# Encoder layer with grouped-query attention, windowed pooling and routed experts

A Trainium2 kernel in raw Bass, and a series of changes to it. Each change is traced through the code, then its result is given.

Five engine programs run the layer in stages that `stage_end` separates by counting `stage_over`. The attention stage loops over four slots; the two 512-column K turns that fill a half fit `SEQ` = 1024, so `GT` is 8, `NSTEP` 32 and `NQB` 16. `steps` unrolls the first and last slot around a hardware loop, and semaphores pass scores, exponentials, transposes and values between the tensor, scalar and vector engines. One PSUM buffer, `ps_m`, carries the key and query transposes, the `add` turns and the `back` turns; `turn_no` numbers those after the six `first_turns`; each turn but number 0 waits on `m_free` before it is written, and each waits on `m_full` before it is read. The `back` turns put odd-head blocks, now paired with the even head, into `mix_at`, which the next stage reads in `mix_hi`.

## The inputs

The reference program's inputs, by name, type and shape:

~~~text
x_prompt: float32 [1, 1024, 1024]
x_sample: float32 [1, 1024, 1024]
ln_in_g: float32 [1024]
ln_in_b: float32 [1024]
w_in: float32 [1, 1024, 1280]
q_norm_g: float32 [1, 64]
k_norm_g: float32 [1, 64]
w_pool: float32 [1, 4, 128, 128]
pool_scale: float32 [1, 512]
w_out: float32 [1, 1024, 1024]
ln1_g: float32 [1, 1024]
ln1_b: float32 [1, 1024]
w_router: float32 [1, 1024, 16]
w_gate: float32 [1, 16, 1024, 2048]
w_up: float32 [1, 16, 1024, 2048]
w_down: float32 [1, 16, 2048, 1024]
ln2_g: float32 [1, 1024]
ln2_b: float32 [1, 1024]
~~~

## The kernel

This version passes the check below. Parts that the changes do not touch are left out, as marked.

~~~python
import numpy as np
from contextlib import ExitStack
import concourse.bass as bass
from concourse import mybir
def encoder_layer(nc, x, ln_in_g, ln_in_b, w_in, qk_gain, w_pool, pool_scale, w_out, ln1_g, ln1_b, w_router,
                  w_gate, w_up, w_down, ln2_g, ln2_b, rope_cos, rope_sin, pool_edge, eye, out):
    f32, f32r, u32 = mybir.dt.float32, mybir.dt.float32r, mybir.dt.uint32
    ALU, ACT, AX = mybir.AluOpType, mybir.ActivationFunctionType, mybir.AxisListType
    P = 128
    TOK, D = x.shape
    GROUPS = 2
    SEQ = TOK // GROUPS
    KD = D // P
    HD = 64
    HEADS, KVH = 8, 2
    AW, KVW = HEADS * HD, KVH * HD
    QKW = AW + KVW
    QKVW = AW + 2 * KVW
    PW = w_in.shape[1] - QKVW
    WINDOWS = (2, 4, 8, 16)
    PAD = max(WINDOWS) // 2
    NW = len(WINDOWS)
    E, _, F = w_gate.shape
    KF = F // P
    CAP = 2 * SEQ // E
    LN_EPS, RMS_EPS, ALPHA = 1e-5, 1e-6, 2.0 ** 0.25
    TILES = TOK // P
    GT = SEQ // P
    def dram(name, shape, dt=f32):
        return nc.dram_tensor(name, shape, dt, kind="Internal").ap()
    xln_d = dram("xln_d", (TOK, D))
    KVC = AW // KVH + 2 * HD
# ... lines 33 to 39 left out
    with ctx:
        def sem(name):
            return ctx.enter_context(nc.semaphore(name))
        def alloc(stack):
            return lambda name, shape, dt=f32: stack.enter_context(nc.sbuf_tensor(name, shape, dt))
        def palloc(stack):
            return lambda name, shape, dt=f32: stack.enter_context(nc.psum_tensor(name, shape, dt))
        def at(eng, value):
            return value if isinstance(value, int) else eng.snap(value)
        def steps(eng, n, body):
            body(0, True, False)
            with eng.Fori(1, n - 1) as i:
                body(i, False, False)
            body(n - 1, False, True)
# ... lines 54 to 65 left out
        PAIRS = TILES // 2
        win_h = sb("win_h", [P, KD, w_in.shape[1]], f32r)
        win_l = sb("win_l", [P, KD, w_in.shape[1]], f32r)
        RAW = 4
# ... lines 70 to 91 left out
        SLOTS = KVH * GROUPS
        QH = HEADS // KVH
        QC = QH * HD
        PAIR_H = QH // 2
# ... lines 96 to 99 left out
        QB = 2 * P
        NQB = QH * SEQ // QB
# ... lines 102 to 134 left out
        KM = w_out.shape[0] // P
# ... lines 136 to 162 left out
        RING = 4
        CHUNK = KD * 2 * P
# ... lines 165 to 178 left out
        GOFF = 32
        ROWS = GOFF + E
# ... lines 181 to 206 left out
        FR = 4
# ... lines 208 to 218 left out
        NCHUNK = 2 * KF // 2 + KF // 2
        NUP = KF
        def used(e, c):
            if c < NUP:
                return gu_done, KF * e + 2 * (c // 2) + 2
            return dn_done, (KF // 2) * e + (c - NUP) + 1
        stage_over = sem("stage_over")
        ident_ready = sem("ident_ready")
        b_const, q_in, k_in, v_in = sem("b_const"), sem("q_in"), sem("k_in"), sem("v_in")
        k_hi, k_split, v_hi, v_split = sem("k_hi"), sem("k_split"), sem("v_hi"), sem("v_split")
        q_split = sem("q_split")
        s_done, max_ready, exp_ready, t_done = sem("s_done"), sem("max_ready"), sem("exp_ready"), sem("t_done")
        pt_hi, pt_lo, pv_done, o_ready = sem("pt_hi"), sem("pt_lo"), sem("pv_done"), sem("o_ready")
        m_full, m_free = sem("m_full"), sem("m_free")
        u_in, m_ready, pm_done, pl_ready = sem("u_in"), sem("m_ready"), sem("pm_done"), sem("pl_ready")
        pool_self = sem("pool_self")
        def stage_end(eng, n):
            eng.drain().then_inc(stage_over, 1)
            eng.wait_ge(stage_over, 5 * n)
        NSTEP = QH * GT
        k_turn_at = {6: (0, 0), 8: (0, 1), 22: (1, 0), 24: (1, 1)}
        q_turn_at = {3: 0, 5: 1}
        def before_step(t, last):
            found = []
            if t in k_turn_at and not last:
                found.append(("K", *k_turn_at[t]))
            if t < NSTEP and t % GT in q_turn_at and not (last and t // GT + 1 == QH):
                found.append(("Q", (t // GT + 1) % QH, q_turn_at[t % GT]))
            return found
        def after_step(t, start):
            pv = t // 2 - 1 if t % 2 == 0 else None
            add = (t - 3) // 2 if t % 2 == 1 else None
            back = (t - 4) // 2 if t % 2 == 0 else None
            if back is not None and (back // (NQB // QH)) % 2 == 0:
                back = None
            return tuple(None if b is not None and (b < 0 and start or b >= NQB) else b for b in (pv, add, back))
        def turns_of(last):
            found = []
            for t in range(NSTEP + (3 if last else 0)):
                found += before_step(t, last)
                _, add, back = after_step(t, False)
                found += [("add", add)] if add is not None else []
                found += [("back", back)] if back is not None else []
            return {what: n for n, what in enumerate(found)}
        turn_mid, turn_last = turns_of(False), turns_of(True)
        TURNS = len(turn_mid)
        first_turns = [("K", 0, 0), ("K", 0, 1), ("K", 1, 0), ("K", 1, 1), ("Q", 0, 0), ("Q", 0, 1)]
        TURN0 = len(first_turns) - 3
        def turn_no(s, last, what):
            return TURNS * s + TURN0 + (turn_last if last else turn_mid)[what]
        def q_turn(s, first, last, h):
            if h == 0:
                return len(first_turns) - 1 if first else turn_no(s - 1, False, ("Q", 0, 1))
            return turn_no(s, last, ("Q", h, 1))
        const_in = sem("const_in")
        x_in = [sem(f"x_in{i}") for i in range(2)]
        win_in = [sem(f"win_in{i}") for i in range(RAW)]
        win_hi, win_lo = sem("win_hi"), sem("win_lo")
        var_ready, sd_ready, xln_ready = sem("var_ready"), sem("sd_ready"), sem("xln_ready")
        xln_st = [sem(f"xln_st{i}") for i in range(2)]
        xt_done, xt_hi, xt_lo = sem("xt_done"), sem("xt_hi"), sem("xt_lo")
        q_done, kv_done, u_done = sem("q_done"), sem("kv_done"), sem("u_done")
        ss_ready, rms_sd = sem("ss_ready"), sem("rms_sd")
        qn_ready, v_ready, roped = sem("qn_ready"), sem("v_ready"), sem("roped")
        u_ready = sem("u_ready")
        q_st = [sem(f"q_st{i}") for i in range(2)]
        k_st = [sem(f"k_st{i}") for i in range(2)]
        v_st = [sem(f"v_st{i}") for i in range(2)]
        u_st = [sem(f"u_st{i}") for i in range(2)]
        eps_set = sem("eps_set")
        stage_a_read = sem("stage_a_read")
        block = ctx.enter_context(nc.Block())
        @block.sync
        def _(sp):
            sp.dma_start(xin[:, 0, :], x[0:P, :]).then_inc(x_in[0], 16)
            sp.dma_start(xin[:, 1, :], x[P:2 * P, :]).then_inc(x_in[1], 16)
            for dst, src in ((ident[:, :], eye), (gain_b[:, 0, :], ln_in_g), (gain_b[:, 1, :], ln_in_b),
                             (cos_t[:, :, :], rope_cos.rearrange("(t p) c -> p t c", p=P)),
# ... lines 297 to 306 left out
            def stage_a(b, first, last_b):
                for hf in range(2):
                    j = 2 * b + hf
                    rows = [bass.ds(at(sp, j * (2 * P) + k * P), P) for k in range(4)] if not (last_b and hf == 1) else \
                        [bass.ds(j * (2 * P) + k * P, P) for k in range(2)]
                    for tt in range(2):
                        sp.wait_ge(xln_ready, 2 * j + tt + 1)
# ... lines 314 to 338 left out
            def load_k(s, first):
                rows = bass.ds(at(sp, s * SEQ), SEQ)
                if not first:
                    sp.wait_ge(k_split, 2 * s)
                sp.dma_start(k_raw[:, :, :], k_d[rows, :].rearrange("(t p) c -> p t c", p=P)).then_inc(k_in, 16)
            def load_v(s, first):
                rows = bass.ds(at(sp, s * SEQ), SEQ)
                if not first:
                    sp.wait_ge(v_split, s)
                sp.dma_start(v_raw[:, :, :], v_d[rows, :].rearrange("(t p) c -> p t c", p=P)).then_inc(v_in, 16)
            def load_q(s, first):
                rows = bass.ds(at(sp, s * SEQ), SEQ)
                if not first:
                    sp.wait_ge(q_split, QH * s)
                sp.dma_start(q_raw[:, :, :], q_d[rows, :].rearrange("(t p) c -> p t c", p=P)).then_inc(q_in, 16)
            load_k(0, True)
            load_q(0, True)
            load_v(0, True)
            def stage_b(s, first, last_s):
                if not last_s:
                    load_k(s + 1, False)
                    load_v(s + 1, False)
                    load_q(s + 1, False)
# ... lines 362 to 372 left out
            def stage_c(b, first, last_b):
                rows = [bass.ds(at(sp, (2 * b + k) * P), P) for k in range(2 if last_b else 4)]
                for sl in range(2):
                    i = 2 * b + sl
                    if not last_b:
                        sp.wait_ge(r_ready, 2 * i + 2)
                        sp.dma_start(res[:, sl, :], xln_d[rows[2 + sl], :]).then_inc(res_in[sl], 16)
                    sp.wait_ge(h_ready, i + 1)
                    sp.dma_start(h_d[rows[sl], :], hid[:, sl, :]).then_inc(h_st[sl], 16)
                    sp.wait_ge(acc_ready, i + 1)
                    sp.dma_start(acc_d[rows[sl], :], acc[:, sl, :]).then_inc(acc_st[sl], 16)
# ... lines 384 to 388 left out
            def stage_e(e, first, last_e):
                ex = bass.ds(e, 1)
                for c in range(NCHUNK):
# ... lines 392 to 394 left out
                    if c < NUP:
                        w = (w_gate, w_up)[c % 2]
                        src = w[ex, :, (c // 2) * 2 * P:(c // 2 + 1) * 2 * P].rearrange("o (k p) f -> p (o k) f", p=P)
                        dst = dst.rearrange("p (k f) -> p k f", k=KD)
                    else:
                        m = c - NUP
                        src = w_down[ex, m * 2 * P:(m + 1) * 2 * P, :].rearrange("o (k p) d -> p (o k) d", p=P)
# ... lines 402 to 409 left out
            def stage_f(b, first, last_b):
                rows = [bass.ds(at(sp, (FR * b + k) * P), P) for k in range(FR if last_b else 2 * FR)]
                for k in range(FR):
                    sp.wait_ge(f_ready, FR * b + k + 1)
                    sp.dma_start(out[rows[k], :], y_out[:, k, :]).then_inc(y_st[k], 16)
                    if not last_b:
                        sp.dma_start(y_raw[:, k, :], acc_d[rows[FR + k], :]).then_inc(y_in[k], 16)
            steps(sp, TILES // FR, stage_f)
            for k in range(FR):
                sp.wait_ge(y_st[k], 16 * TILES // FR)
        @block.tensor
        def _(pe):
            def stage_a(b, first, last_b):
                for hf in range(2):
                    j = 2 * b + hf
                    start = first and hf == 0
                    for tt in range(2):
# ... lines 427 to 433 left out
                        for k in range(KD):
                            last = nc.tensor.transpose(ps_xt[tt][:, k, :], xln[:, tt, k * P:(k + 1) * P], ident[:, :])
                        last.then_inc(xt_done, 1)
                    for tt in range(2):
# ... lines 438 to 440 left out
                        for ps, c0, c1, done in ((ps_q, 0, AW, q_done), (ps_kv, AW, QKVW, kv_done)):
# ... lines 442 to 444 left out
                            for k in range(KD):
# ... lines 446 to 449 left out
                                for n, (a, w) in enumerate(((xt_h, win_h), (xt_h, win_l), (xt_l, win_h))):
                                    last = nc.tensor.matmul(ps[:, 0:c1 - c0], a[:, hf, k, t], w[:, k, c0:c1],
                                                            start=k == 0 and n == 0, stop=k == KD - 1 and n == 2)
                            last.then_inc(done, 1)
                    for cp in range(2):
                        if not start:
                            pe.wait_ge(u_ready, 2 * j - 1 + cp)
                        for c in range(2):
                            c0 = QKVW + (2 * cp + c) * P
                            for k in range(KD):
                                for n, (w, a) in enumerate(((win_h, xt_h), (win_h, xt_l), (win_l, xt_h))):
                                    last = nc.tensor.matmul(ps_u[cp][:, c, :], w[:, k, c0:c0 + P], a[:, hf, k, :],
                                                            start=k == 0 and n == 0, stop=k == KD - 1 and n == 2)
                        last.then_inc(u_done, 1)
            steps(pe, PAIRS // 2, stage_a)
            stage_end(pe, 1)
            pe.wait_ge(b_const, 80)
            pe.wait_ge(ident_ready, 1)
            def through_m(number, what, s):
                if what[0] == "K":
                    _, lo, r = what
                    src = (kd_h, kd_l)[lo]
                    pe.wait_ge(k_split, 2 * s + 2)
                else:
                    _, h, r = what
                    src = q_hl[:, h % 2, :, :]
                    pe.wait_ge(q_split, QH * s + h + 1)
                if not isinstance(number, int) or number > 0:
                    pe.wait_ge(m_free, number)
                for c in range(4):
                    last = nc.tensor.transpose(ps_m[:, c, :].bitcast(f32r), src[:, 4 * r + c, :], ident_r[:, :])
                last.then_inc(m_full, 1)
            def scores(s, t, kt_at, early, q_number):
                h = t // GT
                keys = [bass.ds(at(pe, kt_at + c * 512), 512) for c in range(SEQ // 512)]
                if t % GT == 0:
                    pe.wait_ge(m_free, q_number + 1)
                if not early:
                    pe.wait_ge(exp_ready, NSTEP * s + t - 1)
                q = qt_hl[:, h % 2, (t % GT) * P:(t % GT + 1) * P]
                for c in range(SEQ // 512):
                    cols = slice(c * 512, (c + 1) * 512)
                    nc.tensor.matmul(ps_s[t % 2][:, cols], q, kt_h[:, keys[c]], start=True, stop=False)
                    last = nc.tensor.matmul(ps_s[t % 2][:, cols], q, kt_l[:, keys[c]], start=False, stop=True)
                last.then_inc(s_done, 1)
            for n, what in enumerate(first_turns):
                through_m(n, what, 0)
            scores(0, 0, 0, True, q_turn(0, True, False, 0))
            scores(0, 1, 0, True, None)
            def stage_b(s, first, last_s):
                here = at(pe, (s % 2) * SEQ)
                there = at(pe, ((s + 1) % 2) * SEQ)
                def m_turn(what):
                    pe.wait_ge(m_free, turn_no(s, last_s, what))
                def transposes(t):
                    pe.wait_ge(exp_ready, NSTEP * s + t + 1)
                    for r in range(2):
                        if not (first and t == 0):
                            pe.wait_ge(pt_lo, 2 * (NSTEP * s + t) + r - 1)
                        for c in range(4):
                            k = 4 * r + c
                            last = nc.tensor.transpose(ps_t[r][:, c, :], prob[:, t % 2, k * P:(k + 1) * P], ident[:, :])
                        last.then_inc(t_done, 1)
                def values(b):
                    pe.wait_ge(pt_lo, 2 * (NSTEP * s + 2 * b + 2))
                    if b == 0:
                        pe.wait_ge(v_split, s + 1)
                    if not (first and b == 0):
                        pe.wait_ge(o_ready, NQB * s + b)
                    for k in range(GT):
                        for n, pt in enumerate((pt_h, pt_l)):
                            last = nc.tensor.matmul(ps_pv[:, 0:QB], v_hl[:, k, :], pt[:, b % 2, k, :],
                                                    start=k == 0 and n == 0, stop=k == GT - 1 and n == 1)
                    last.then_inc(pv_done, 1)
                def add_halves(b):
                    pe.wait_ge(o_ready, NQB * s + b + 1)
                    m_turn(("add", b))
                    for c in range(2):
                        last = nc.tensor.matmul(ps_m[:, c, 0:HD], o_hl[:, b % 2, c * P:(c + 1) * P], ident2[:, :],
                                                start=True, stop=True)
                    last.then_inc(m_full, 1)
                def back(b):
                    m_turn(("back", b))
                    for c in range(2):
                        i = (2 * b + c) % GT
                        last = nc.tensor.transpose(ps_m[:, c, :], at_tok[:, i, :], ident[:, :])
                    last.then_inc(m_full, 1)
                for t in range(NSTEP + (3 if last_s else 0)):
                    if t < NSTEP:
                        if t + 2 < NSTEP:
                            scores(s, t + 2, here, False, q_turn(s, first, last_s, (t + 2) // GT))
                        elif not last_s:
                            scores(s + 1, t + 2 - NSTEP, there, False, q_turn(s + 1, False, None, 0))
                        for what in before_step(t, last_s):
                            ahead = what[0] == "K" or what[1] == 0
                            through_m(turn_no(s, last_s, what), what, s + 1 if ahead else s)
                        transposes(t)
                    pv, add, bk = after_step(t, first)
                    if pv is not None:
                        values(pv)
                    if add is not None:
                        add_halves(add)
                    if bk is not None:
                        back(bk)
            steps(pe, SLOTS, stage_b)
            for n in range(GROUPS * NW):
# ... lines 556 to 559 left out
                for c in range(SEQ // 512):
                    last = nc.tensor.matmul(ps_s[n % 2][:, c * 512:(c + 1) * 512], wp_sb[:, w, :],
                                            mix_pl[:, w, g * SEQ + c * 512:g * SEQ + (c + 1) * 512], start=True, stop=True)
                last.then_inc(pm_done, 1)
            stage_end(pe, 2)
            pe.wait_ge(c_const, 48)
            def out_proj(i, sl, c, start, first_tile):
# ... lines 567 to 570 left out
                for k in range(KM):
                    if first_tile and c == 0:
                        pe.wait_ge(wo_lo, k + 1)
                    cols = slice(c * 512, (c + 1) * 512)
                    for n, (a, w) in enumerate(((mx_h, wo_h), (mx_h, wo_l), (mx_l, wo_h))):
                        last = nc.tensor.matmul(ps_o[sl][:, cols], a[:, sl, k, :], w[:, k, cols],
                                                start=k == 0 and n == 0, stop=k == KM - 1 and n == 2)
                last.then_inc(o_done, 1)
            def h_transposes(i, sl, start):
                pe.wait_ge(h_ready, i + 1)
                if not start:
                    pe.wait_ge(ht_ready, i)
                for k in range(KD):
                    last = nc.tensor.transpose(ps_ht[:, k, :], hid[:, sl, k * P:(k + 1) * P], ident[:, :])
                last.then_inc(ht_done, 1)
            def router(i, start):
                pe.wait_ge(ht_ready, i + 1)
                if not start:
                    pe.wait_ge(l_ready, i)
                for k in range(KD):
                    last = nc.tensor.matmul(ps_l[:, 0:E], ht[:, k, :], wr_sb[:, k, :], start=k == 0, stop=k == KD - 1)
                last.then_inc(l_done, 1)
            def stage_c(b, first):
                for sl in range(2):
                    i = 2 * b + sl
                    out_proj(i, sl, 0, first, first and sl == 0)
                    if not first:
                        router(i - 2, first)
                    out_proj(i, sl, 1, first, first and sl == 0)
                    if not (first and sl == 0):
                        h_transposes(i - 1, 1 - sl, first)
# ... lines 602 to 618 left out
            nc.tensor.transpose(ps_x[:, 0, 0:ROWS], top_v[:, :], ident[0:ROWS, 0:ROWS])
            nc.tensor.transpose(ps_x[:, 1, 0:ROWS], top_f[:, :], ident[0:ROWS, 0:ROWS]).then_inc(d_step, 1)
            pe.wait_ge(top_ready, 2)
            XR = GROUPS * KD // 4
            def x_round(e, n, start):
                g, r = divmod(n, KD // 4)
                pe.wait_ge(x_in_g[g], 16 * (e + 1))
                if not start:
                    pe.wait_ge(x_lo, XR * e + n)
                for c in range(4):
                    k = 4 * r + c
                    last = nc.tensor.transpose(ps_x[:, c, :], xg[:, g, k * P:(k + 1) * P], ident[:, :])
                last.then_inc(xt_d, 1)
# ... lines 632 to 672 left out
        def _(act):
            act.wait_ge(eps_set, 1)
            def ln_in_sd(j):
                for tt in range(2):
                    act.wait_ge(var_ready, 2 * j + tt + 1)
                    nc.scalar.activation(sd[:, tt, :], mv[:, tt, 1:2], ACT.Sqrt, bias=eps[:, 0:1]).then_inc(sd_ready, 1)
            def stage_a(b, first, last_b):
                for hf in range(2):
# ... lines 681 to 703 left out
                    if not (last_b and hf == 1):
                        ln_in_sd(j + 1)
                    row = at(act, j * (2 * P))
                    for cp in range(2):
                        act.wait_ge(u_done, 2 * j + cp + 1)
# ... lines 709 to 711 left out
                    act.wait_ge(u_ready, 2 * j + 2)
                    act.dma_start(ut_d[:, :, bass.ds(row, 2 * P)].rearrange("w p t -> p w t"),
                                  ust[:, hf, :, :]).then_inc(u_st[hf], 16)
            ln_in_sd(0)
# ... lines 716 to 721 left out
            def k_hi_copy(s):
                act.wait_ge(k_in, 16 * s + 16)
                for d in range(2):
                    last = nc.scalar.activation(kd_h[:, :, d * HD:(d + 1) * HD], k_raw[:, :, :], ACT.Copy)
                last.then_inc(k_hi, 1)
            def v_hi_copy(s, first):
                act.wait_ge(v_in, 16 * s + 16)
                if not first:
                    act.wait_ge(pv_done, NQB * s)
                nc.scalar.activation(v_hl[:, :, 0:HD], v_raw[:, :, :], ACT.Copy).then_inc(v_hi, 1)
            def from_m(number, what, kt_at):
                act.wait_ge(m_full, number + 1)
                src = ps_m[:, :, :].rearrange("p c t -> p (c t)")
                if what[0] == "K":
                    _, lo, r = what
                    nc.scalar.activation((kt_h, kt_l)[lo][:, bass.ds(kt_at + r * 512, 512)], src, ACT.Copy).then_inc(m_free, 1)
                else:
                    _, h, r = what
                    last = nc.scalar.activation(qt_hl[:, h % 2, r * 512:(r + 1) * 512], src, ACT.Copy, scale=HD ** -0.5)
                    last.then_inc(m_free, 1)
            def exp(s, t, early):
                act.wait_ge(max_ready, NSTEP * s + t + 1)
                if not early:
                    act.wait_ge(t_done, 2 * (NSTEP * s + t - 1))
                i = t % (2 * GT)
                nc.scalar.activation(prob[:, t % 2, :], ps_s[t % 2][:, :], ACT.Exp, bias=nmax[:, t % 2:t % 2 + 1],
                                     accum_out=rsum[:, i:i + 1]).then_inc(exp_ready, 1)
            k_hi_copy(0)
            for n, what in enumerate(first_turns):
                from_m(n, what, 0)
            v_hi_copy(0, True)
            exp(0, 0, True)
            exp(0, 1, True)
            def stage_b(s, first, last_s):
                def hi(t):
                    b = t // 2
                    for r in range(2):
                        act.wait_ge(t_done, 2 * (NSTEP * s + t) + r + 1)
                        if t % 2 == 0 and r == 0 and not (first and b < 2):
                            act.wait_ge(pv_done, NQB * s + b - 1)
                        nc.scalar.activation(pt_h[:, b % 2, 4 * r:4 * r + 4, (t % 2) * P:(t % 2 + 1) * P],
                                             ps_t[r][:, :, :], ACT.Copy).then_inc(pt_hi, 1)
                there = at(act, ((s + 1) % 2) * SEQ)
                col = at(act, s * SEQ + (s // 2) * (2 * SEQ))
                col_before = 0 if first else at(act, s * SEQ - SEQ + ((s - 1) // 2) * (2 * SEQ))
                mix = mix_at.rearrange("p v j t -> p (v j t)")
                for t in range(NSTEP + (3 if last_s else 0)):
                    if t < NSTEP:
                        for what in before_step(t, last_s):
                            from_m(turn_no(s, last_s, what), what, there)
                        hi(t)
                        if t + 2 < NSTEP:
                            exp(s, t + 2, False)
                        elif not last_s:
                            exp(s + 1, t + 2 - NSTEP, False)
                        if t == 3 and not last_s:
                            k_hi_copy(s + 1)
                    pv, add, bk = after_step(t, first)
                    if pv is not None:
                        act.wait_ge(pv_done, NQB * s + pv + 1)
                        nc.scalar.activation(o_hl[:, pv % 2, :], ps_pv[:, 0:QB], ACT.Copy).then_inc(o_ready, 1)
                        if pv == -1:
                            v_hi_copy(s, False)
                    if bk is not None:
                        act.wait_ge(m_full, turn_no(s, last_s, ("back", bk)) + 1)
                        pair, qb = divmod(bk % NQB, GT)
                        off = pair * TOK + (qb % (GT // 2)) * QB
                        nc.scalar.activation(mix[:, bass.ds((col if bk >= 0 else col_before) + off, QB)],
                                             ps_m[:, 0:2, :].rearrange("p c t -> p (c t)"), ACT.Copy).then_inc(m_free, 1)
            steps(act, SLOTS, stage_b)
            for n in range(GROUPS * NW):
                g, w = divmod(n, NW)
                act.wait_ge(pm_done, n + 1)
                act.wait_ge(b_const, 80)
                nc.scalar.activation(mix_pl[:, w, g * SEQ:(g + 1) * SEQ], ps_s[n % 2][:, :], ACT.Identity,
                                     scale=psc[:, w:w + 1]).then_inc(pl_ready, 1)
            stage_end(act, 2)
            def mix_hi(i, sl, start):
                if not start:
                    act.wait_ge(o_done, 2 * i - 2)
                cols = bass.ds(at(act, i * P), P)
                nc.scalar.activation(mx_h[:, sl, 0:NW, :], mix_at.rearrange("p v j t -> p (v j) t")[:, :, cols], ACT.Copy)
                nc.scalar.activation(mx_h[:, sl, NW:KM, :], mix_pl[:, :, cols], ACT.Copy).then_inc(mx_hi, 1)
            mix_hi(0, 0, True)
            for k in range(KM):
                act.wait_ge(wo_in[k % 2], 16 * (k // 2 + 1))
                nc.scalar.activation(wo_h[:, k, :], wo_raw[:, k % 2, :], ACT.Copy).then_inc(wo_hi, 1)
            def logit_copy(i):
                act.wait_ge(l_done, i + 1)
                nc.scalar.activation(logits[:, bass.ds(i, 1), :], ps_l[:, 0:E].unsqueeze(1), ACT.Copy).then_inc(l_ready, 1)
            def ht_copy(i, start):
                act.wait_ge(ht_done, i + 1)
                if not start:
                    act.wait_ge(l_done, i)
                nc.scalar.activation(ht[:, :, :], ps_ht[:, :, :], ACT.Copy).then_inc(ht_ready, 1)
            def stage_c(b, first, last_b):
                for sl in range(2):
                    i = 2 * b + sl
                    if not (last_b and sl == 1):
                        mix_hi(i + 1, 1 - sl, first and sl == 0)
                    if not first:
                        logit_copy(i - 2)
                    if not (first and sl == 0):
                        ht_copy(i - 1, first)
                    act.wait_ge(c_var, i + 1)
                    nc.scalar.activation(sd[:, sl, :], mv[:, sl, 1:2], ACT.Sqrt, bias=eps[:, 0:1]).then_inc(c_sd, 1)
# ... lines 828 to 832 left out
            def w_hi_copy(e, c, start):
                act.wait_ge(w_dma[c % RING], 16 * ((NCHUNK // RING) * e + c // RING + 1))
                if not start:
                    act.wait_ge(*(used(e, c - RING) if c >= RING else used(e - 1, NCHUNK + c - RING)))
                nc.scalar.activation(w_h[:, c % RING, :], w_raw[:, c % RING, :], ACT.Copy).then_inc(w_hi, 1)
            act.wait_ge(d_exp, 1)
            nc.scalar.activation(logits[:, :, :], logits[:, :, :], ACT.Exp).then_inc(d_exp, 1)
            for c in range(RING):
                w_hi_copy(0, c, True)
            XR = GROUPS * KD // 4
            def x_hi_copy(e, n):
                g, r = divmod(n, KD // 4)
                act.wait_ge(xt_d, XR * e + n + 1)
                nc.scalar.activation(x_h[:, 4 * r:4 * r + 4, g * CAP:(g + 1) * CAP], ps_x[:, :, :], ACT.Copy).then_inc(x_hi, 1)
            for n in range(XR):
                x_hi_copy(0, n)
            def stage_e(e, first, last_e):
# ... lines 850 to 866 left out
                for g in range(GROUPS):
                    if not first:
                        act.wait_ge(scat[g], 16 * e)
                    nc.scalar.activation(ysb[:, g, :], ps_y[g][:, :], ACT.Identity,
                                         scale=gate_w8[:, bass.ds(e + g * GOFF, 1)]).then_inc(y_ready, 1)
            steps(act, E, stage_e)
            stage_end(act, 4)
            def stage_f(b, first, last_b):
                for k in range(FR):
                    act.wait_ge(f_var, FR * b + k + 1)
                    nc.scalar.activation(fsd[:, k, :], fmv[:, k, 1:2], ACT.Sqrt, bias=eps[:, 0:1]).then_inc(f_sd, 1)
            steps(act, TILES // FR, stage_f)
        @block.vector
        def _(dve):
# ... lines 881 to 884 left out
            def split_w(k):
                dve.wait_ge(win_hi, k + 1)
                nc.vector.tensor_tensor(win_l[:, k, :], win_raw[:, k % RAW, :], win_h[:, k, :].bitcast(f32),
                                        ALU.subtract).then_inc(win_lo, 1)
            def ln_in_stats(j):
                for tt in range(2):
                    dve.wait_ge(x_in[tt], 16 * j + 16)
                    for c in range(2):
                        nc.vector.bn_stats(bst[:, tt, c, :], xin[:, tt, c * 512:(c + 1) * 512])
                    dve.drain()
                    nc.vector.bn_aggr(mv[:, tt, :], bst[:, tt, :, :]).then_inc(var_ready, 1)
            def ln_in_apply(j, start):
                for tt in range(2):
# ... lines 898 to 905 left out
                    nc.vector.scalar_tensor_tensor(xln[:, tt, :], xln[:, tt, :], rs[:, tt, :], gain_b[:, 1, :],
                                                   ALU.mult, ALU.add).then_inc(xln_ready, 1)
            def stage_a(b, first, last_b):
                for hf in range(2):
# ... lines 910 to 916 left out
                    for tt in range(2):
                        i = 2 * j + tt
                        H = HEADS + KVH
# ... lines 920 to 942 left out
            def k_lo_sub(s):
                dve.wait_ge(k_hi, s + 1)
                for d in range(2):
                    nc.vector.tensor_tensor(kd_l[:, :, d * HD:(d + 1) * HD], k_raw[:, :, :],
                                            kd_h[:, :, d * HD:(d + 1) * HD].bitcast(f32), ALU.subtract).then_inc(k_split, 1)
            def v_lo_sub(s):
                dve.wait_ge(v_hi, s + 1)
                nc.vector.tensor_tensor(v_hl[:, :, HD:2 * HD], v_raw[:, :, :], v_hl[:, :, 0:HD].bitcast(f32),
                                        ALU.subtract).then_inc(v_split, 1)
            def row_max(s, t):
                dve.wait_ge(s_done, NSTEP * s + t + 1)
                nc.vector.reduce_max(nmax[:, t % 2:t % 2 + 1], ps_s[t % 2][:, :], axis=AX.X,
                                     negate=True).then_inc(max_ready, 1)
            k_lo_sub(0)
            row_max(0, 0)
            row_max(0, 1)
            v_lo_sub(0)
            def stage_b(s, first, last_s):
                def lo(t):
                    b = t // 2
                    for r in range(2):
                        dve.wait_ge(pt_hi, 2 * (NSTEP * s + t) + r + 1)
                        cols = slice((t % 2) * P, (t % 2 + 1) * P)
                        nc.vector.tensor_tensor(pt_l[:, b % 2, 4 * r:4 * r + 4, cols], ps_t[r][:, :, :],
                                                pt_h[:, b % 2, 4 * r:4 * r + 4, cols].bitcast(f32), ALU.subtract).then_inc(pt_lo, 1)
                for t in range(NSTEP + (3 if last_s else 0)):
                    if t < NSTEP:
                        if t + 2 < NSTEP:
                            row_max(s, t + 2)
                        elif not last_s:
                            row_max(s + 1, t + 2 - NSTEP)
                        lo(t)
                        if t == 1 and not first:
                            v_lo_sub(s)
                        if t == 4 and not last_s:
                            k_lo_sub(s + 1)
                    _, add, _ = after_step(t, first)
                    if add is not None:
                        h, i = (add % NQB) // (GT // 2), (2 * add) % GT
                        j = (2 * add) % (2 * GT)
                        nc.vector.reciprocal(rinv[:, j:j + 2], rsum[:, j:j + 2])
                        dve.drain()
                        dve.wait_ge(m_full, turn_no(s, last_s, ("add", add)) + 1)
                        nc.vector.tensor_tensor(at_tok[:, i:i + 2, (h % 2) * HD:(h % 2 + 1) * HD], ps_m[:, 0:2, 0:HD],
                                                rinv[:, j:j + 2].unsqueeze(2).to_broadcast([P, 2, HD]),
                                                ALU.mult).then_inc(m_free, 1)
            steps(dve, SLOTS, stage_b)
            stage_end(dve, 2)
            def mix_lo(i, sl):
                cols = bass.ds(at(dve, i * P), P)
                dve.wait_ge(mx_hi, i + 1)
                nc.vector.tensor_tensor(mx_l[:, sl, 0:NW, :], mix_at.rearrange("p v j t -> p (v j) t")[:, :, cols],
                                        mx_h[:, sl, 0:NW, :].bitcast(f32), ALU.subtract)
                nc.vector.tensor_tensor(mx_l[:, sl, NW:KM, :], mix_pl[:, :, cols],
                                        mx_h[:, sl, NW:KM, :].bitcast(f32), ALU.subtract).then_inc(mx_lo, 1)
# ... lines 998 to 1003 left out
            def stage_c(b, first, last_b):
                for sl in range(2):
# ... lines 1006 to 1013 left out
                    for c in range(2):
                        cols = slice(c * 512, (c + 1) * 512)
                        dve.wait_ge(o_done, 2 * i + c + 1)
                        nc.vector.scalar_tensor_tensor(hid[:, sl, cols], res[:, sl, cols], ALPHA, ps_o[sl][:, cols],
                                                       ALU.mult, ALU.add).then_inc(r_ready, 1)
                        dve.wait_ge(r_ready, 2 * i + c + 1)
                        nc.vector.bn_stats(bst[:, sl, c, :], hid[:, sl, cols])
# ... lines 1021 to 1027 left out
                    nc.vector.scalar_tensor_tensor(hid[:, sl, :], hid[:, sl, :], rs[:, sl, :], gain_b[:, 1, :],
                                                   ALU.mult, ALU.add).then_inc(h_ready, 1)
            steps(dve, TILES // 2, stage_c)
            stage_end(dve, 3)
# ... lines 1032 to 1046 left out
            def w_lo_sub(e, c):
                dve.wait_ge(w_hi, NCHUNK * e + c + 1)
                nc.vector.tensor_tensor(w_l[:, c % RING, :], w_raw[:, c % RING, :], w_h[:, c % RING, :].bitcast(f32),
                                        ALU.subtract).then_inc(w_lo, 1)
# ... lines 1051 to 1060 left out
            dve.drain()
            nc.vector.tensor_scalar(top_f[GOFF:ROWS, :], top_f[GOFF:ROWS, :], float(SEQ), None, ALU.add).then_inc(top_ready, 1)
            dve.wait_ge(d_step, 2)
            nc.vector.tensor_copy(gate_w8[:, :], ps_x[:, 0, 0:ROWS])
# ... lines 1065 to 1067 left out
            XR = GROUPS * KD // 4
            def x_lo_sub(e, n):
                g, r = divmod(n, KD // 4)
                dve.wait_ge(x_hi, XR * e + n + 1)
                dst = (slice(None), slice(4 * r, 4 * r + 4), slice(g * CAP, (g + 1) * CAP))
                nc.vector.tensor_tensor(x_l[dst], ps_x[:, :, :], x_h[dst].bitcast(f32), ALU.subtract).then_inc(x_lo, 1)
# ... lines 1074 to 1100 left out
            def stage_f(b, first, last_b):
# ... lines 1102 to 1107 left out
                for k in range(FR):
# ... lines 1109 to 1115 left out
                    nc.vector.scalar_tensor_tensor(y_out[:, k, :], y_out[:, k, :], frs[:, k, :], gain_b[:, 1, :],
                                                   ALU.mult, ALU.add).then_inc(f_ready, 1)
            steps(dve, TILES // FR, stage_f)
        @block.gpsimd
        def _(pool):
            pool.wait_ge(const_in, 96)
            def stage_a(b, first, last_b):
                for hf in range(2):
                    j = 2 * b + hf
                    start = first and hf == 0
                    for tt in range(2):
                        i = 2 * j + tt
                        H = HEADS + KVH
# ... lines 1129 to 1196 left out
            def stage_c(b, first, last_b):
                for sl in range(2):
                    i = 2 * b + sl
                    pool.wait_ge(h_ready, i + 1)
                    if not first:
                        pool.wait_ge(acc_st[sl], 16 * b)
                    nc.gpsimd.tensor_tensor(acc[:, sl, :], hid[:, sl, :], alpha[:, 0:1].to_broadcast([P, D]),
                                            ALU.mult).then_inc(acc_ready, 1)
            steps(pool, TILES // 2, stage_c)
            stage_end(pool, 3)
            XR = GROUPS * KD // 4
            nc.gpsimd.memset(no_shift[:, :], 0)
            pool.wait_ge(top_ready, 2)
            def gather(e, start):
                if not start:
                    pool.wait_ge(xt_d, XR * e)
                for g in range(GROUPS):
                    nc.gpsimd.tensor_copy(idx_g[:, g:g + 1], idx_t[:, bass.ds(e + g * GOFF, 1)])
                pool.drain()
                for g in range(GROUPS):
                    pool.indirect_dma_start(out=xg[:, g, :], out_offset=None, in_=h_d[:, :],
                                            in_offset=bass.IndirectOffsetOnAxis(ap=idx_g[:, g:g + 1], axis=0)
                                            ).then_inc(x_in_g[g], 16)
            def scatter(e):
# ... lines 1221 to 1226 left out
                for g in range(GROUPS):
                    pool.indirect_dma_start(out=acc_d[:, :], in_=ysb[:, g, :], in_offset=None,
                                            out_offset=bass.IndirectOffsetOnAxis(ap=idx_s[:, g:g + 1], axis=0),
                                            compute_op=ALU.add).then_inc(scat[g], 16)
                for g in range(GROUPS):
                    pool.wait_ge(scat[g], 16 * (e + 1))
            gather(0, True)
            def stage_e(e, first, last_e):
                if not last_e:
                    gather(e + 1, False)
                scatter(e)
            steps(pool, E, stage_e)
            stage_end(pool, 4)
_INS = ["x", "ln_in_g", "ln_in_b", "w_in", "qk_gain", "w_pool", "pool_scale", "w_out", "ln1_g", "ln1_b", "w_router",
        "w_gate", "w_up", "w_down", "ln2_g", "ln2_b", "rope_cos", "rope_sin", "pool_edge", "eye"]
def lay_out(x_prompt, x_sample, ln_in_g, ln_in_b, w_in, q_norm_g, k_norm_g, w_pool, pool_scale, w_out,
# ... lines 1243 to 1249 left out
    col = np.tile(np.arange(grid_w), seq // grid_w).astype(np.float32)[:, None] * inv.astype(np.float32)
# ... lines 1251 to 1258 left out
    gains = np.concatenate([np.tile(q_norm_g[0], 8), np.tile(k_norm_g[0], 2)])
    return {
# ... lines 1261 to 1266 left out
        "rope_cos": np.tile(cos, (2, 1)), "rope_sin": np.tile(sin, (2, 1)),
# ... lines 1268 to 1270 left out
def kernel(**inputs):
# ... lines 1272 to 1276 left out
    args = [nc.dram_tensor(f"in_{n}", arrays[f"in_{n}"].shape, mybir.dt.float32, kind="ExternalInput").ap() for n in _INS]
    shape = arrays["in_x"].shape
    y = nc.dram_tensor("out_y", shape, mybir.dt.float32, kind="ExternalOutput").ap()
# ... lines 1280 to 1284 left out
~~~

## The check

Each version is built for the chip and then run in the instruction-level simulator with its race detector on. The run must end, and the outputs must be finite and agree with the reference within bounds. A version can fail by a data race (a PSUM bank conflict among them), a semaphore race, a deadlock, NaN or inf, wrong values, a read of memory that it has not written, or a refusal by the build. The simulator fills memory that was never written with NaN and refuses most reads of bytes that still belong to an earlier tile.

## Change 1, to the kernel above

~~~diff
--- before.py
+++ after.py
@@ -481,16 +481,16 @@
                 last.then_inc(m_full, 1)
             def scores(s, t, kt_at, early, q_number):
                 h = t // GT
-                keys = [bass.ds(at(pe, kt_at + c * 512), 512) for c in range(SEQ // 512)]
                 if t % GT == 0:
                     pe.wait_ge(m_free, q_number + 1)
                 if not early:
                     pe.wait_ge(exp_ready, NSTEP * s + t - 1)
                 q = qt_hl[:, h % 2, (t % GT) * P:(t % GT + 1) * P]
                 for c in range(SEQ // 512):
+                    k = bass.ds(kt_at + c * 512, 512)
                     cols = slice(c * 512, (c + 1) * 512)
-                    nc.tensor.matmul(ps_s[t % 2][:, cols], q, kt_h[:, keys[c]], start=True, stop=False)
-                    last = nc.tensor.matmul(ps_s[t % 2][:, cols], q, kt_l[:, keys[c]], start=False, stop=True)
+                    nc.tensor.matmul(ps_s[t % 2][:, cols], q, kt_h[:, k], start=True, stop=False)
+                    last = nc.tensor.matmul(ps_s[t % 2][:, cols], q, kt_l[:, k], start=False, stop=True)
                 last.then_inc(s_done, 1)
             for n, what in enumerate(first_turns):
                 through_m(n, what, 0)
@@ -498,7 +498,7 @@
             scores(0, 1, 0, True, None)
             def stage_b(s, first, last_s):
                 here = at(pe, (s % 2) * SEQ)
-                there = at(pe, ((s + 1) % 2) * SEQ)
+                there = at(pe, SEQ - (s % 2) * SEQ)
                 def m_turn(what):
                     pe.wait_ge(m_free, turn_no(s, last_s, what))
                 def transposes(t):
@@ -761,7 +761,7 @@
                             act.wait_ge(pv_done, NQB * s + b - 1)
                         nc.scalar.activation(pt_h[:, b % 2, 4 * r:4 * r + 4, (t % 2) * P:(t % 2 + 1) * P],
                                              ps_t[r][:, :, :], ACT.Copy).then_inc(pt_hi, 1)
-                there = at(act, ((s + 1) % 2) * SEQ)
+                there = at(act, SEQ - (s % 2) * SEQ)
                 col = at(act, s * SEQ + (s // 2) * (2 * SEQ))
                 col_before = 0 if first else at(act, s * SEQ - SEQ + ((s - 1) // 2) * (2 * SEQ))
                 mix = mix_at.rearrange("p v j t -> p (v j t)")
~~~

The change slices the key columns in `scores` with `bass.ds(kt_at + c * 512, 512)` in place of snapped starts, and computes `there` on both engines as `SEQ - (s % 2) * SEQ`. Two things are to be checked: whether `there` names the same half of `kt_h` and `kt_l` for writer and reader in every slot, and whether the matmuls accept a start that is an expression over a snapped value.

The scalar engine's `from_m` writes the next slot's keys at `there` plus `r * 512`, and `scores(s + 1, t + 2 - NSTEP, there, ...)` reads them. Both `there` lines give 1024, 0, 1024 for s = 0, 1, 2, and `here` is 0, 1024, 0, 1024 over the four slots, so each `there` is the next `here`. The first such read, at t = 30, waits on `m_free` for the turn `("Q", 0, 1)` of t = 29, which follows the K turns at 6, 8, 22 and 24. A half is refilled only after a K turn queued behind its last `scores`; the Trainium skill, "TensorE: Matmul & The Clock Gate", states that matmuls complete in program order, so the old keys have been read.

`here` and `there` still go through `at`, which leaves the integers of slots 0 and 3 alone. In the loop, `kt_at + c * 512` adds a constant to a snapped value, the form `from_m` uses in `bass.ds(kt_at + r * 512, 512)`. It names the columns of `keys[c]`, and the two snaps per call are gone while the two per body stay. Both places hold.

Verdict: it passes the check.

Result: the version passed the check.

## Change 2, to the kernel above

~~~diff
--- before.py
+++ after.py
@@ -497,8 +497,8 @@
             scores(0, 0, 0, True, q_turn(0, True, False, 0))
             scores(0, 1, 0, True, None)
             def stage_b(s, first, last_s):
-                here = at(pe, (s % 2) * SEQ)
-                there = at(pe, ((s + 1) % 2) * SEQ)
+                here = (s % 2) * SEQ
+                there = SEQ - here
                 def m_turn(what):
                     pe.wait_ge(m_free, turn_no(s, last_s, what))
                 def transposes(t):
~~~

The change leaves `here` in the tensor engine's `stage_b` as an unsnapped expression, derives `there` from it as `SEQ - here`, and keeps the snaps in `scores`. Two things are to be checked: whether each `at(pe, kt_at + c * 512)` in `scores` yields the current slot's column start from an unsnapped `kt_at`, and whether `there` selects the half of `kt_h` and `kt_l` that `from_m` fills for the next slot.

`at` returns an integer unchanged and otherwise calls `eng.snap(value)`. In slots 0 and 3 `s` is an integer, so `here` is 0 or 1024 and the keys start at constants. In the loop, `here` is an expression over the loop value, and every `scores` call snaps `kt_at + c * 512` itself for c = 0 and 1. `s` does not change within the body, so each snap made from `here` yields the current slot's start, or that start plus 512. The body makes two snaps fewer than before, since `here` and `there` no longer take one each.

`SEQ - here` is 1024, 0, 1024 for s = 0, 1, 2. The scalar engine's `((s + 1) % 2) * SEQ` has the same three values, and `from_m` adds `r * 512` to it. In slot 3 `there` is unread, because the branch is `elif not last_s`. The call at t = 30 waits for `m_free` to reach `q_number + 1`. Every turn after number 0 waits for `m_free` to reach its own number before it is written, so that count covers all four K copies. The matmuls read finished keys from the right half.

Verdict: it passes the check.

Result: the version passed the check.

## Change 3, on top of change 1

~~~diff
--- before.py
+++ after.py
@@ -248,7 +248,7 @@
         def after_step(t, start):
             pv = t // 2 - 1 if t % 2 == 0 else None
             add = (t - 3) // 2 if t % 2 == 1 else None
-            back = (t - 4) // 2 if t % 2 == 0 else None
+            back = (t - 4) // 2 if t % 2 == 0 and t >= 2 else None
             if back is not None and (back // (NQB // QH)) % 2 == 0:
                 back = None
             return tuple(None if b is not None and (b < 0 and start or b >= NQB) else b for b in (pv, add, back))
@@ -263,7 +263,7 @@
         turn_mid, turn_last = turns_of(False), turns_of(True)
         TURNS = len(turn_mid)
         first_turns = [("K", 0, 0), ("K", 0, 1), ("K", 1, 0), ("K", 1, 1), ("Q", 0, 0), ("Q", 0, 1)]
-        TURN0 = len(first_turns) - 3
+        TURN0 = len(first_turns) - 2
         def turn_no(s, last, what):
             return TURNS * s + TURN0 + (turn_last if last else turn_mid)[what]
         def q_turn(s, first, last, h):
@@ -481,6 +481,7 @@
                 last.then_inc(m_full, 1)
             def scores(s, t, kt_at, early, q_number):
                 h = t // GT
+                keys = [bass.ds(at(pe, kt_at + c * 512), 512) for c in range(SEQ // 512)]
                 if t % GT == 0:
                     pe.wait_ge(m_free, q_number + 1)
                 if not early:
@@ -761,7 +762,7 @@
                             act.wait_ge(pv_done, NQB * s + b - 1)
                         nc.scalar.activation(pt_h[:, b % 2, 4 * r:4 * r + 4, (t % 2) * P:(t % 2 + 1) * P],
                                              ps_t[r][:, :, :], ACT.Copy).then_inc(pt_hi, 1)
-                there = at(act, SEQ - (s % 2) * SEQ)
+                there = at(act, ((s + 1) % 2) * SEQ)
                 col = at(act, s * SEQ + (s // 2) * (2 * SEQ))
                 col_before = 0 if first else at(act, s * SEQ - SEQ + ((s - 1) // 2) * (2 * SEQ))
                 mix = mix_at.rearrange("p v j t -> p (v j t)")
~~~

The change limits `back` in `after_step` to `t >= 2`, sets `TURN0` to `len(first_turns) - 2`, adds snapped `keys` that `scores` does not read, and restores the scalar engine's earlier `there`. Two things are to be checked: whether every odd-head block of every slot still gets its `back` turn into `mix_at`, and whether `turn_no` matches the order of turns on `m_full` and `m_free`.

Without `start`, `back` is `(t - 4) // 2` on even t, so t = 30 gives block 13. Slots 0, 1 and 2 stop at t = 31. Their blocks 14 and 15 were left to the next slot's t = 0 and t = 2, as -2 and -1. With `t >= 2`, t = 0 returns None, and block 14 of those three slots has no `back` turn; only slot 3, which reaches t = 32, carries its own.

`turns_of` uses the same `after_step`, so `TURNS` falls from 36 to 35. Slot 0 skips indices 0 and 1, `("add", -1)` and `("back", -1)`; `("Q", 1, 0)` has index 2 and number 6, right after the six `first_turns`. Slot 0 ends at 38 and slot 1 begins at 39, so the waits are met. The unread `keys` and the restored `there` change no column.

The attention stage therefore finishes. For block 14, `pair` is 1 and `off` is `TOK + 512`, 256 columns. `mix_hi` for tile 4 reads columns 512 to 639 of every row of `mix_at`, including pair 1 of slots 0 and 2, which were never filled. The simulator refuses such a read.

Verdict: it reads memory that it has not written, or goes out of bounds.

Result: the version read memory that it had not written, or went out of bounds.

~~~text
RuntimeError: Attempt to read data for sbuf tensor mix_at (id: 32) accessed memory that's potentially conflicting with
  - win_h (line 44, 
~~~

## Change 4, on top of change 1

~~~diff
--- before.py
+++ after.py
@@ -263,7 +263,7 @@
         turn_mid, turn_last = turns_of(False), turns_of(True)
         TURNS = len(turn_mid)
         first_turns = [("K", 0, 0), ("K", 0, 1), ("K", 1, 0), ("K", 1, 1), ("Q", 0, 0), ("Q", 0, 1)]
-        TURN0 = len(first_turns) - 3
+        TURN0 = len(first_turns) - 2
         def turn_no(s, last, what):
             return TURNS * s + TURN0 + (turn_last if last else turn_mid)[what]
         def q_turn(s, first, last, h):
@@ -497,8 +497,8 @@
             scores(0, 0, 0, True, q_turn(0, True, False, 0))
             scores(0, 1, 0, True, None)
             def stage_b(s, first, last_s):
-                here = at(pe, (s % 2) * SEQ)
-                there = at(pe, SEQ - (s % 2) * SEQ)
+                here = (s % 2) * SEQ
+                there = SEQ - here
                 def m_turn(what):
                     pe.wait_ge(m_free, turn_no(s, last_s, what))
                 def transposes(t):
~~~

The change sets `TURN0` to `len(first_turns) - 2` and leaves `here` and `there` on the tensor engine as unsnapped expressions. Two things are to be checked: whether `TURN0` offsets exactly the turns that `turns_of` counts and the first slot skips, so that waits on `m_free` and `m_full` can be met, and whether the unsnapped starts give `scores` the right columns of `kt_h` and `kt_l`.

`turns_of` calls `after_step(t, False)`, so its list opens with `("back", -2)` at t = 0, `("add", -1)` at t = 1, `("back", -1)` at t = 2 and `("Q", 1, 0)` at t = 3, indices 0 to 3. Slot 0 passes `start` as true and drops three of them. The six `first_turns` are numbers 0 to 5 and leave `m_full` and `m_free` at 6. With `TURN0` equal to 4, `("Q", 1, 0)` becomes number 7, so number 6 belongs to no turn.

At t = 3 the tensor engine's `through_m` waits for `m_free` >= 7. The next increment is due from the scalar engine's `from_m`, which waits for `m_full` >= 8. `m_full` stays at 6, because its next increment stands behind the tensor engine's wait. The vector engine's `lo(3)` needs `pt_hi` = 7, which `hi(3)` gives only after that `from_m`, and its first `add` comes after `lo(3)`.

In slot 0 `here` and `there` are the integers 0 and 1024, and `scores` reads the right columns. The circle closes in slot 0, before the loop uses an unsnapped start.

Verdict: it deadlocks.

Result: the version deadlocked.

~~~text
DeadlockException: Deadlock detected!
simulate(): machine quiescent with 20 timeline(s) still parked — deadlock:
  core 0 I-11867: parked on SemWait { wait: SyncWait { sync_type: semaphore, id: 174, ant_name: Some("pt_hi"), wait_mode: sem_ge_imm, wait_value: Some(7), wait_reg: None }, receive_overhead_ns: 7 }
  core 0 I-11869: parked on DeviceAcquire { device: Engine { engine: DVE, component: WAIT_STAGE }, role: OTHER, parts: DeviceParts { mask: 65535, mode: 0 } }
  core 0 I-11870: parked on DeviceAcquire { device: Engine { engine: DVE, component: WAIT_STAGE }, role: OTHER, parts: DeviceParts { mask: 65535, mode: 0 } }
  core 0 I-11871: parked on DeviceAcquire { device: Engine { engine: DVE, component: WAIT_STAGE }, role: OTHER, parts: DeviceParts { mask: 65535, mode: 0 } }
[cut]
~~~

## Change 5, on top of change 1

~~~diff
--- before.py
+++ after.py
@@ -248,10 +248,10 @@
         def after_step(t, start):
             pv = t // 2 - 1 if t % 2 == 0 else None
             add = (t - 3) // 2 if t % 2 == 1 else None
-            back = (t - 4) // 2 if t % 2 == 0 else None
+            back = (t - 4) // 2 if t % 2 == 0 and t >= 2 else None
             if back is not None and (back // (NQB // QH)) % 2 == 0:
                 back = None
-            return tuple(None if b is not None and (b < 0 and start or b >= NQB) else b for b in (pv, add, back))
+            return tuple(None if b is not None and b < 0 and start else b for b in (pv, add, back))
         def turns_of(last):
             found = []
             for t in range(NSTEP + (3 if last else 0)):
@@ -263,7 +263,7 @@
         turn_mid, turn_last = turns_of(False), turns_of(True)
         TURNS = len(turn_mid)
         first_turns = [("K", 0, 0), ("K", 0, 1), ("K", 1, 0), ("K", 1, 1), ("Q", 0, 0), ("Q", 0, 1)]
-        TURN0 = len(first_turns) - 3
+        TURN0 = len(first_turns) - 2
         def turn_no(s, last, what):
             return TURNS * s + TURN0 + (turn_last if last else turn_mid)[what]
         def q_turn(s, first, last, h):
@@ -497,8 +497,8 @@
             scores(0, 0, 0, True, q_turn(0, True, False, 0))
             scores(0, 1, 0, True, None)
             def stage_b(s, first, last_s):
-                here = at(pe, (s % 2) * SEQ)
-                there = at(pe, SEQ - (s % 2) * SEQ)
+                here = (s % 2) * SEQ
+                there = SEQ - here
                 def m_turn(what):
                     pe.wait_ge(m_free, turn_no(s, last_s, what))
                 def transposes(t):
~~~

The change limits `back` to `t >= 2`, drops the `b >= NQB` test from `after_step`, lowers the `TURN0` deduction to two, and leaves `here` and `there` unsnapped on the tensor engine. Two things are to be checked: whether every block that `after_step` returns in the last slot's extra steps has its `pt_lo` increments, and whether every odd-head block still reaches `mix_at` through a `back` turn.

In slot 3 the steps run from t = 0 to 34. At t = 32 `pv` is 15, and at t = 34 it is 16, which the `b >= NQB` test used to remove. `values(16)` starts by waiting for `pt_lo` >= 2 * (96 + 34) = 260. The vector engine's `lo` adds two per step under `if t < NSTEP`, 64 per slot and 256 in all. The tensor engine stops there.

For `back`, t = 30 gives block 13. The next slot's t = 0, which gave -2 for block 14, now returns None, so block 14 of slots 0 to 2 never reaches `mix_at`. Numbering still fits: slot 0 skips two listed turns and `TURN0` is 4. This second fault shows only when `mix_hi` reads `mix_at`, after `stage_end(act, 2)`.

That point is not reached. At t = 34 the scalar engine waits for `pv_done` >= 65, with 64 given; number 65 would come from `values(16)`. The vector engine, its last `lo` done, waits in `stage_end` for `stage_over` = 10, which lacks the counts of the tensor and scalar engines. Nothing can add to `pt_lo`.

Verdict: it deadlocks.

Result: the version deadlocked.

~~~text
DeadlockException: Deadlock detected!
simulate(): machine quiescent with 7 timeline(s) still parked — deadlock:
  The program has branches, so an instruction said to be still to come may never run.
  Core 0: PE is stuck at I-5454 (EventSemaphore, just before kernel.py:521): pt_lo (Sem175) is 256 and must be >= 260. Everything found on this core that adds to it has run; DVE I-12920 (TensorTensor, kernel.py:966) is the last in program order.
  Core 0: PL is stuck at I-14363 (EventSemaphore, just before kernel.py:1203): stage_over (Sem159) is 8 and must be >= 10. ACT I-10831 (Drain, just before kernel.py:803) would add 1, but comes 18 instructions after I-10804, where ACT is stuck; 11 more instructions would add to it.
[cut]
~~~

## Change 6, on top of change 1

~~~diff
--- before.py
+++ after.py
@@ -248,10 +248,10 @@
         def after_step(t, start):
             pv = t // 2 - 1 if t % 2 == 0 else None
             add = (t - 3) // 2 if t % 2 == 1 else None
-            back = (t - 4) // 2 if t % 2 == 0 else None
+            back = (t - 4) // 2 if t % 2 == 0 and t >= 2 else None
             if back is not None and (back // (NQB // QH)) % 2 == 0:
                 back = None
-            return tuple(None if b is not None and (b < 0 and start or b >= NQB) else b for b in (pv, add, back))
+            return tuple(None if b is not None and b < 0 and start else b for b in (pv, add, back))
         def turns_of(last):
             found = []
             for t in range(NSTEP + (3 if last else 0)):
@@ -263,7 +263,7 @@
         turn_mid, turn_last = turns_of(False), turns_of(True)
         TURNS = len(turn_mid)
         first_turns = [("K", 0, 0), ("K", 0, 1), ("K", 1, 0), ("K", 1, 1), ("Q", 0, 0), ("Q", 0, 1)]
-        TURN0 = len(first_turns) - 3
+        TURN0 = len(first_turns) - 2
         def turn_no(s, last, what):
             return TURNS * s + TURN0 + (turn_last if last else turn_mid)[what]
         def q_turn(s, first, last, h):
@@ -761,7 +761,7 @@
                             act.wait_ge(pv_done, NQB * s + b - 1)
                         nc.scalar.activation(pt_h[:, b % 2, 4 * r:4 * r + 4, (t % 2) * P:(t % 2 + 1) * P],
                                              ps_t[r][:, :, :], ACT.Copy).then_inc(pt_hi, 1)
-                there = at(act, SEQ - (s % 2) * SEQ)
+                there = at(act, ((s + 1) % 2) * SEQ)
                 col = at(act, s * SEQ + (s // 2) * (2 * SEQ))
                 col_before = 0 if first else at(act, s * SEQ - SEQ + ((s - 1) // 2) * (2 * SEQ))
                 mix = mix_at.rearrange("p v j t -> p (v j t)")
~~~

The change limits `back` to `t >= 2`, removes the `b >= NQB` test in `after_step`, sets `TURN0` to `len(first_turns) - 2`, and restores the scalar engine's earlier `there`. Two things are to be checked: whether each odd-head block of each slot is carried into `mix_at` by some `back` turn, and whether `values` in the last slot's extra steps waits only for `pt_lo` counts that `lo` reaches.

For `back`, even t gives `(t - 4) // 2`: 13 at t = 30, and in the following slot -2 at t = 0 and -1 at t = 2 for blocks 14 and 15. The test `t >= 2` removes the -2, and slots 0 to 2 have no step 32, so their block 14 misses `mix_at`. The turn numbers agree, since slot 0 now skips two listed turns and `TURN0` is 4. `((s + 1) % 2) * SEQ` equals the former `there`.

`values(b)` waits for `pt_lo` >= 2 * (NSTEP * s + 2 * b + 2). In slot 3, t = 32 gives b = 15 and 256, the full total: `lo` adds two in each of 32 steps of four slots. At t = 34, `t // 2 - 1` is 16; without `b >= NQB` it is kept, and the wait asks for 260.

The tensor engine stops at that wait. The scalar engine needs `pv_done` = 65 at the same step, and only 64 blocks are done. The vector engine has left its loop and waits for `stage_over` = 10, short of both their counts. `mix_hi` lies behind that barrier, so the missing block is never read and the hang comes first.

Verdict: it deadlocks.

Result: the version deadlocked.

~~~text
DeadlockException: Deadlock detected!
simulate(): machine quiescent with 7 timeline(s) still parked — deadlock:
  The program has branches, so an instruction said to be still to come may never run.
  Core 0: PE is stuck at I-5454 (EventSemaphore, just before kernel.py:521): pt_lo (Sem175) is 256 and must be >= 260. Everything found on this core that adds to it has run; DVE I-12916 (TensorTensor, kernel.py:966) is the last in program order.
  Core 0: SP is stuck at I-326 (DMACopy, kernel.py:366): stage_over (Sem159) is 8 and must be >= 10. PL I-14390 (Drain, just before kernel.py:1208) would add 1, but comes 17 instructions after I-14359, where PL is stuck; 11 more instructions would add to it.
[cut]
~~~
